# A change to a kernel

A Trainium2 kernel in Tile for eight cores. Each change is traced through the code before it is run; then its result is given, and at the end why.

## The inputs

From the reference program:

~~~python
D_MODEL = 1024
BATCH = 1
SEQ = 1024
DEPTH = 2
GRID_W = 64
N_EVEN = (DEPTH + 1) // 2
N_ODD = DEPTH // 2
EPS = 1e-6
DA_HEADS = 4
DA_HEAD_DIM = 64
DA_WIDTH = DA_HEADS * 2 * DA_HEAD_DIM
Q_BLOCK = 128
T5_BUCKETS = 32
T5_MAX_DIST = 128
LRU_WIDTH = D_MODEL // 2
LRU_BLOCKS = 8
LRU_BLOCK = LRU_WIDTH // LRU_BLOCKS
CONV_W = 4
CONV_PAD = (2, 1)
LRU_C = 8.0
EVEN_IN = 4 * DA_WIDTH + 2 * LRU_WIDTH
EVEN_MIX = DA_WIDTH + LRU_WIDTH
NA_HEADS = 16
NA_HEAD_DIM = 64
NA_WIDTH = NA_HEADS * NA_HEAD_DIM
NA_WIN_R = 8
NA_WIN_C = 16
ODD_IN = 4 * NA_WIDTH
kernel_name = "hybrid_diffattn_rglru_natten_encoder"
_drawn_inputs = setup_float32
def setup_float32(seed: int = 0) -> dict:
    key = jax.random.key(0)
    ks = jax.random.split(key, 24)
    f32 = jnp.float32
    D = D_MODEL
    nrm = lambda k, shape, s: jax.random.normal(k, shape, f32) * s
    a0 = jax.random.uniform(ks[16], (N_EVEN, 2, LRU_WIDTH), f32, 0.9, 0.999)
    p0 = a0 ** (1.0 / LRU_C)
    lru_lambda = jnp.log(p0) - jnp.log1p(-p0)
    return {
        "x": nrm(ks[0], (BATCH, SEQ, D), 1.0),
        "c": nrm(ks[1], (BATCH, D), 1.0),
        "ada_w": nrm(ks[2], (DEPTH, D, 3 * D), 0.5 * D ** -0.5),
        "ada_b": nrm(ks[3], (DEPTH, 3 * D), 0.01),
        "norm_g": 1.0 + nrm(ks[4], (DEPTH, D), 0.02),
        "final_g": 1.0 + nrm(ks[5], (D,), 0.02),
        "t5_table": nrm(ks[6], (DA_HEADS, T5_BUCKETS), 0.5),
        "even_w_in": nrm(ks[7], (N_EVEN, D, EVEN_IN), D ** -0.5),
        "even_w_out": nrm(ks[8], (N_EVEN, EVEN_MIX, D), EVEN_MIX ** -0.5),
        "da_lam": nrm(ks[9], (N_EVEN, 4, DA_HEAD_DIM), 0.1),
        "da_subln_g": 1.0 + nrm(ks[10], (N_EVEN, 2 * DA_HEAD_DIM), 0.02),
        "lru_conv_w": nrm(ks[11], (N_EVEN, CONV_W, LRU_WIDTH), CONV_W ** -0.5),
        "lru_conv_b": nrm(ks[12], (N_EVEN, LRU_WIDTH), 0.01),
        "lru_w_a": nrm(ks[13], (N_EVEN, 2, LRU_BLOCKS, LRU_BLOCK, LRU_BLOCK), LRU_BLOCK ** -0.5),
        "lru_b_a": nrm(ks[14], (N_EVEN, 2, LRU_WIDTH), 0.01),
        "lru_w_x": nrm(ks[15], (N_EVEN, 2, LRU_BLOCKS, LRU_BLOCK, LRU_BLOCK), LRU_BLOCK ** -0.5),
        "lru_b_x": nrm(ks[17], (N_EVEN, 2, LRU_WIDTH), 0.01),
        "lru_lambda": lru_lambda,
        "odd_w_in": nrm(ks[18], (N_ODD, D, ODD_IN), D ** -0.5),
        "odd_w_out": nrm(ks[19], (N_ODD, NA_WIDTH, D), NA_WIDTH ** -0.5),
        "na_rpb": nrm(ks[20], (N_ODD, NA_HEADS, 2 * NA_WIN_R - 1, 2 * NA_WIN_C - 1), 0.3),
    }
def setup_float32(seed=0):
    import zlib
    import numpy as np
    out = dict(_drawn_inputs(seed))
    spreads = {}
    factors = {'norm_g': 5.652,
     't5_table': 6.088,
     'da_lam': 8.0,
     'da_subln_g': 8.0,
     'lru_conv_b': 4.292,
     'lru_b_a': 8.0,
     'lru_b_x': 8.0,
     'na_rpb': 7.455}
    for name, (base, spread) in spreads.items():
        noise = np.random.default_rng([zlib.crc32(name.encode()), seed]).standard_normal(out[name].shape)
        drawn = base * np.exp(spread * noise) if base else spread * noise
        out[name] = __import__('jax').numpy.asarray(drawn.astype(out[name].dtype))
    for name, factor in factors.items():
        out[name] = (out[name] * factor).astype(out[name].dtype)
    return out
def setup_inputs():
    return {k: jnp.asarray(v).astype(jnp.bfloat16) for k, v in setup_float32(0).items()}
~~~

## The kernel

This version passes the check below.

~~~python
import numpy as np
import ml_dtypes
import concourse.bass as bass
from concourse import mybir
BF = mybir.dt.bfloat16
HF = mybir.dt.float16
F32 = mybir.dt.float32
A = mybir.AluOpType
AF = mybir.ActivationFunctionType
X = mybir.AxisListType.X
ALL = ("core_a", "core_b", "hbm")
GROUPS = [list(range(8))]
EPS = 1e-6
NEG = -1.0e30
def input_shard_spec():
    return {
        "x": (None, ALL, None),
        "ada_w": (None, None, ALL),
        "ada_b": (None, ALL),
        "lru_conv_w": (None, None, ALL),
        "lru_conv_b": (None, ALL),
        "lru_w_a": (None, None, ALL, None, None),
        "lru_w_x": (None, None, ALL, None, None),
        "lru_b_a": (None, None, ALL),
        "lru_b_x": (None, None, ALL),
        "lru_lambda": (None, None, ALL),
    }
def _bucket(rel):
    nb, max_exact = 16, 8
    n = np.abs(rel)
    nf = np.maximum(n, 1).astype(np.float32)
    large = max_exact + (
        np.log(nf / np.float32(max_exact)) / np.float32(np.log(128 / max_exact)) * np.float32(nb - max_exact)
    ).astype(np.int32)
    large = np.minimum(large, nb - 1)
    return np.where(rel > 0, nb, 0) + np.where(n < max_exact, n, large)
def _constants():
    bf = ml_dtypes.bfloat16
    onehot = np.zeros((32, 2048), np.float32)
    rel = np.arange(2047) - 1023
    onehot[_bucket(rel), np.arange(2047)] = 1.0
    p = 127 - np.arange(128)
    rl, c = p // 16, p % 16
    masks = []
    for rh in range(2):
        r = 8 * rh + rl
        rs = np.clip(r - 4, 0, 8)
        kr = 4 * rh + np.arange(12)
        rok = (kr[None] >= rs[:, None]) & (kr[None] < rs[:, None] + 8)
        for cb, c0, w in ((0, 8, 24), (1, 0, 32), (3, 0, 24)):
            qc = 16 * cb + c
            st = np.clip(qc - 8, 0, 48)
            kc = 16 * cb - 8 + c0 + np.arange(w)
            cok = (kc[None] >= st[:, None]) & (kc[None] < st[:, None] + 16)
            masks.append(np.where(rok[:, :, None] & cok[:, None, :], 0.0, NEG).reshape(128, -1))
    ident = np.eye(128, dtype=np.float32)
    packed = np.concatenate([ident, ident[::-1]], axis=1)
    return onehot.astype(bf), packed.astype(np.float16), np.concatenate(masks, axis=1).astype(bf)
def kernel(tc, ins, outs):
    _body(tc, ins, outs, None)
def _body(tc, ins, outs, dbg):
    nc = tc.nc
    with (
        tc.sbuf_pool(name="sb", bufs=1) as sb,
        tc.sbuf_pool(name="wk", bufs=2) as wk,
        tc.psum_pool(name="ps", bufs=2) as ps,
        tc.tile_pool(name="dr", bufs=1, space=bass.MemoryType.DRAM) as dr,
    ):
        E = mybir.EngineType
        with tc.manual_schedule(engines={E.PE, E.Activation}):
            _emit(tc, nc, ins, outs, sb, wk, ps, dr, dbg or (lambda *a: None))
def _emit(tc, nc, ins, outs, sb, wk, ps, dr, dbg):
    oh_np, pk_np, mk_np = _constants()
    oh_d = nc.inline_tensor(oh_np, name="c_onehot")
    pk_d = nc.inline_tensor(pk_np, name="c_packed")
    mk_d = nc.inline_tensor(mk_np, name="c_masks")
    SYNC = mybir.DependencyInfo(mybir.DependencyClass.Sync, mybir.DependencyReason.DATA)
    def pp(shape, dt=F32, name="pp"):
        return ps.tile(shape, dt, name=name, tag="pp", bufs=2)
    def ps2(shape, dt=F32, name="S"):
        return ps.tile(shape, dt, name=name, tag="S", bufs=2)
    def ps1(shape, dt=F32, name="PT"):
        return ps.tile(shape, dt, name=name, tag="PT", bufs=2)
    def load(out, in_, gate=None, eng=None):
        d = (eng or nc.sync).dma_start(out=out, in_=in_)
        if gate is not None:
            tc.add_manual_dep(d.ins, gate.ins.name, SYNC)
        return d
    def warm(n):
        w = ps1([128, 512], name="warm")
        for _ in range(n):
            nc.tensor.matmul(w[:], lhsT=onesb[:], rhs=xrow[:, 0:512], start=True, stop=True)
    nc.scalar.preload_act_table_set("exp_and_others")
    xrow = sb.tile([128, 1024], BF, name="xrow")
    load(xrow[:], ins["x"][0])
    vra = sb.tile([30, 128], BF, name="vra")
    vrb = sb.tile([10, 128], BF, name="vrb")
    nc.vector.memset(vrb[:], 0.0)
    wab = sb.tile([128, 2, 128], BF, name="wab")
    nc.vector.memset(wab[:], 0.0)
    load(vra[0:8, :], ins["c"][0].rearrange("(r f) -> r f", f=128), eng=nc.scalar)
    pk = sb.tile([128, 256], HF, name="pk")
    load(pk[:], pk_d[:, :])
    ident = pk[:, 0:128]
    flip = pk[:, 128:256]
    ada0 = sb.tile([128, 8, 384], BF, name="ada0", tag="ada0")
    ada0_src = ins["ada_w"][0].rearrange("(k p) f -> p k f", p=128)
    load(ada0[:, 0:4], ada0_src[:, 0:4])
    load(vra[8:24, :], ins["norm_g"][:, :].rearrange("l (r f) -> (l r) f", f=128), eng=nc.scalar)
    load(ada0[:, 4:8], ada0_src[:, 4:8])
    load(vra[24:30, :], ins["ada_b"][:, :].rearrange("l (r f) -> (l r) f", f=128), eng=nc.scalar)
    dalam = sb.tile([128, 4, 64], BF, name="dalam")
    load(vrb[2:6, 0:64], ins["lru_conv_w"][0], eng=nc.gpsimd)
    for d in range(2):
        sl = slice(d * 64, (d + 1) * 64)
        load(vrb[1:2, sl], ins["lru_conv_b"][0:1, :], eng=nc.gpsimd)
    load(vrb[7:8, :], ins["lru_b_a"][0].rearrange("d c -> (d c)").unsqueeze(0), eng=nc.gpsimd)
    load(vrb[8:9, :], ins["lru_b_x"][0].rearrange("d c -> (d c)").unsqueeze(0), eng=nc.gpsimd)
    pid_sp = nc.sync.partition_id()
    h_sp = pid_sp // 2
    m_sp = pid_sp % 2
    W0 = sb.tile([128, 8, 640], BF, name="W0", tag="W0")
    win0 = ins["even_w_in"][0].rearrange("(k p) (j c) -> p k j c", p=128, c=512)
    def load_w0(j, gate=None):
        load(W0[:, :, j * 128:(j + 1) * 128], win0[:, :, j, bass.ds(h_sp * 128, 128)], gate)
    t5c = sb.tile([32, 1], BF, name="t5c")
    onehot = sb.tile([32, 2048], BF, name="onehot", tag="oh")
    load(t5c[:], ins["t5_table"][bass.ds(h_sp, 1), :].rearrange("o b -> b o"))
    load(onehot[:], oh_d[:, :])
    load_w0(1)
    load(W0[:, :, 512:576], win0[:, :, 4, bass.ds(pid_sp * 64, 64)])
    load(W0[:, :, 576:640], win0[:, :, 5, bass.ds(pid_sp * 64, 64)])
    mhalf = sb.tile([128, 8], F32, name="mhalf")
    nc.vector.memset(mhalf[:], -0.5)
    ones = sb.tile([128, 128], HF, name="ones")
    nc.vector.memset(ones[:], 1.0)
    onesb = sb.tile([128, 128], BF, name="onesb")
    nc.vector.memset(onesb[:], 1.0)
    cst = sb.tile([128, 3], F32, name="cst")
    nc.vector.memset(cst[:, 0:1], 1.0)
    nc.vector.memset(cst[:, 1:2], float(np.log(0.25)))
    nc.vector.memset(cst[:, 2:3], EPS)
    xpad = sb.tile([64, 1027], HF, name="xpad")
    nc.vector.memset(xpad[:, 0:2], 0.0)
    nc.vector.memset(xpad[:, 1026:1027], 0.0)
    RP = 768
    rz = sb.tile([2, RP], BF, name="rz")
    nc.vector.memset(rz[:], 0.0)
    def rstd_col(ssq, n, cols, name):
        ms = wk.tile([128, cols], F32, name=name + "_ms", tag="rs_ms")
        nc.vector.tensor_scalar(ms[:], ssq, 1.0 / n, EPS, A.mult, A.add)
        r = wk.tile([128, cols], F32, name=name, tag="rs_r")
        nc.gpsimd.tensor_tensor(r[:], ms[:], mhalf[:, 0:cols], A.pow)
        return r
    junk = sb.tile([128, 1024], BF, name="junk")
    identb = sb.tile([128, 128], BF, name="identb")
    nc.vector.tensor_copy(identb[:], ident)
    ssq0 = wk.tile([128, 2], F32, name="ssq0")
    nc.scalar.activation(junk[:, 0:512], xrow[:, 0:512], AF.Square, accum_out=ssq0[:, 0:1])
    load(vrb[9:10, :], ins["lru_lambda"][0].rearrange("d c -> (d c)").unsqueeze(0), eng=nc.scalar)
    load(vrb[0:1, :], ins["da_subln_g"][0:1, :], eng=nc.scalar)
    load(dalam[:].rearrange("p a b -> p (a b)"),
         ins["da_lam"][:, :, :].rearrange("o a b -> o (a b)").to_broadcast([128, 256]), eng=nc.scalar)
    junk2 = sb.tile([128, 512], BF, name="junk2")
    nc.vector.tensor_tensor_reduce(junk2[:], xrow[:, 512:1024], xrow[:, 512:1024], 1.0, 0.0, A.mult, A.add,
                                   accum_out=ssq0[:, 1:2])
    sst = wk.tile([128, 1], F32, name="sst")
    nc.vector.tensor_tensor(sst[:], ssq0[:, 0:1], ssq0[:, 1:2], A.add)
    r0 = rstd_col(sst[:], 1024, 1, "rstd0")
    pv = pp([128, 30], BF, name="pv")
    nc.tensor.transpose(pv[:], vra[:], identb[0:30, 0:30])
    vc = sb.tile([128, 30], F32, name="vc")
    nc.vector.tensor_copy(vc[:], pv[:])
    th = wk.tile([128, 8], F32, name="th")
    nc.scalar.activation(th[:], vc[:, 0:8], AF.Tanh, scale=0.5)
    xh = sb.tile([128, 1024], HF, name="xh", tag="xh")
    for q in range(2):
        nc.vector.tensor_scalar(xh[:, q * 512:(q + 1) * 512], xrow[:, q * 512:(q + 1) * 512], r0[:], None, A.mult)
    cact = sb.tile([128, 8, 2], BF, name="cact")
    def c_act():
        nc.vector.scalar_tensor_tensor(th[:], th[:], 1.0, vc[:, 0:8], A.add, A.mult)
        nc.vector.tensor_scalar(th[:], th[:], 0.5, None, A.mult)
        nc.vector.tensor_copy(cact[:, :, 0], th[:])
        nc.vector.tensor_tensor(cact[:, :, 1], th[:], cact[:, :, 0], A.subtract)
    def mods_mm(l, ada):
        pm = (pp if l == 0 else ps1)([128, 3, 2], name="pm")
        for b in range(3):
            for k in range(8):
                nc.tensor.matmul(pm[:, b, :], lhsT=ada[:, k, b * 128:(b + 1) * 128], rhs=cact[:, k, :],
                                 start=(k == 0), stop=(k == 7))
        mod = sb.tile([128, 3], F32, name=f"mod{l}")
        nc.vector.tensor_tensor(mod[:], pm[:, :, 0], vc[:, 24 + 3 * l:27 + 3 * l], A.add)
        nc.vector.tensor_tensor(mod[:], pm[:, :, 1], mod[:], A.add)
        return mod
    def amul_of(l, modall):
        mf = modall[:].rearrange("p a b -> p (a b)")
        amul = sb.tile([128, 8], F32, name=f"amul{l}")
        nc.vector.scalar_tensor_tensor(amul[:], mf[:, 8:16], 1.0, vc[:, 8 + 8 * l:16 + 8 * l], A.add, A.mult)
        return mf, amul
    hs0 = sb.tile([128, 2, 8, 64], HF, name="hs0", tag="hs")
    hT = sb.tile([128, 2, 8, 512], HF, name="hT", tag="hbuf")
    modall0 = sb.tile([128, 8, 3], F32, name="modall0")
    with tc.collective(replica_groups=GROUPS, shared_outs=[hT[:], modall0[:]], sems=3) as cc:
        xps = []
        for q in range(2):
            xp = pp([128, 4, 128], HF, name="xhT")
            for k in range(4):
                kk = 4 * q + k
                nc.tensor.transpose(xp[:, k, :], xh[:, kk * 128:(kk + 1) * 128], ident)
            xps.append(xp)
        for c in range(2):
            for q in range(2):
                dst = hs0[:, c, 4 * q:4 * q + 4, :].rearrange("p k (r t) -> p k r t", r=2)
                src = xps[q][:].rearrange("p k (r c t) -> p c k r t", r=2, c=2)[:, c]
                if q == 0:
                    sent = nc.vector.tensor_copy(dst, src)
                else:
                    nc.scalar.copy(dst, src)
        c_act()
        def bc(c):
            return cc.remote_dma_broadcast_einops(hT[:, c], hs0[:, c].rearrange("p k t -> p (k t)"), remote_sem=cc.sems[c],
                                                  repeat="R p f -> S p R f")
        incs = [bc(0)]
        mod0 = mods_mm(0, ada0)
        inc2 = cc.remote_dma_broadcast_einops(modall0[:], mod0[:], remote_sem=cc.sems[2], repeat="R p f -> S p R f")
        incs.append(bc(1))
        cc.wait_inc(cc.sems[0], incs[0], acquire=[hT[:, 0]])
        cc.wait_inc(cc.sems[2], inc2, acquire=[modall0[:]])
        cc.wait_inc(cc.sems[1], incs[1], acquire=[hT[:, 1]])
    load_w0(0, sent)
    load_w0(3, sent)
    for d in range(2):
        sl = slice(d * 64, (d + 1) * 64)
        load(wab[sl, 0, sl], ins["lru_w_a"][0, d, 0])
        load(wab[sl, 1, sl], ins["lru_w_x"][0, d, 0])
    pvb = ps1([128, 10], BF, name="pvb")
    nc.tensor.transpose(pvb[:], vrb[:], identb[0:10, 0:10])
    vb = sb.tile([128, 10], F32, name="vb")
    nc.vector.tensor_copy(vb[:], pvb[:])
    ls = wk.tile([128, 2], F32, name="ls")
    for d in range(2):
        nc.vector.tensor_tensor_reduce(junk[:, 0:64], dalam[:, 2 * d, :], dalam[:, 2 * d + 1, :], 1.0, 0.0, A.mult, A.add,
                                       accum_out=ls[:, d:d + 1])
    hb = sb.tile([128, 2], F32, name="hb")
    nc.vector.tensor_scalar(hb[:], vb[:, 7:9], 0.5, None, A.mult)
    subl = sb.tile([128, 1], F32, name="subl")
    nc.vector.tensor_scalar(subl[:], vb[:, 0:1], 0.4, None, A.mult)
    dw = sb.tile([64, 4, 64], HF, name="dw")
    for j in range(4):
        nc.vector.tensor_scalar(dw[:, j, :], ident[0:64, 0:64], vb[0:64, 2 + j:3 + j], None, A.mult)
    nc.scalar.preload_act_table_set("natural_log_exp_and_others")
    le = wk.tile([128, 2], F32, name="le")
    nc.scalar.activation(le[:], ls[:], AF.Exp)
    spa = wk.tile([128, 1], F32, name="spa")
    nc.vector.tensor_scalar(spa[:], vb[:, 9:10], -1.0, None, A.mult)
    nc.vector.tensor_tensor(spa[:], spa[:], vb[:, 9:10], A.min)
    spt = wk.tile([128, 1], F32, name="spt")
    nc.scalar.activation(spt[:], spa[:], AF.Exp)
    spl = wk.tile([128, 1], F32, name="spl")
    nc.scalar.activation(spl[:], spt[:], AF.Ln, bias=cst[:, 0:1])
    nc.scalar.preload_act_table_set("exp_and_others")
    neglam = sb.tile([128, 1], F32, name="neglam")
    nc.vector.scalar_tensor_tensor(neglam[:], le[:, 1:2], -0.2, le[:, 0:1], A.add, A.subtract)
    spm = wk.tile([128, 1], F32, name="spm")
    nc.vector.tensor_scalar(spm[:], vb[:, 9:10], 0.0, None, A.min)
    sp4 = sb.tile([128, 2], F32, name="sp4")
    nc.vector.tensor_tensor(spl[:], spl[:], spm[:], A.subtract)
    nc.vector.tensor_scalar(sp4[:, 0:1], spl[:], -4.0, None, A.mult)
    nc.vector.tensor_scalar(sp4[:, 1:2], spl[:], -8.0, None, A.mult)
    pt5 = ps1([128, 16], name="pt5")
    for q in range(16):
        nc.tensor.matmul(pt5[:, q:q + 1], lhsT=onehot[:, q::16], rhs=t5c[:], start=True, stop=True)
    trow = sb.tile([128, 16], BF, name="trow")
    nc.vector.tensor_copy(trow[:], pt5[:])
    td = dr.tile([1, 2112], BF, name="td")
    load(td[0:1, bass.ds(m_sp * 64, 2048)].rearrange("o (p q) -> (o p) q", q=16), trow[:])
    xTp = ps2([128, 8, 128], BF, name="xTp")
    for k in range(8):
        nc.tensor.transpose(xTp[:, k, :], xrow[:, k * 128:(k + 1) * 128], identb[:])
    xT = sb.tile([128, 8, 128], BF, name="xT")
    nc.scalar.copy(xT[:], xTp[:])
    warm(8)
    mf0, amul0 = amul_of(0, modall0)
    aff = []
    def affine(c):
        for k in range(8):
            t = hT[:, c, :, k * 64:(k + 1) * 64]
            aff.append(nc.vector.tensor_scalar(t, t, amul0[:, k:k + 1], mf0[:, k:k + 1], A.mult, A.add))
    def proj(c, wsl, tag=pp):
        p = tag([128, 512], name="pj")
        for k in range(8):
            nc.tensor.matmul(p[:].rearrange("p (r t) -> p r t", t=64), lhsT=W0[:, k, wsl],
                             rhs=hT[:, c, :, k * 64:(k + 1) * 64], start=(k == 0), stop=(k == 7))
        return p
    pid_pe = nc.tensor.partition_id()
    m_pe = pid_pe % 2
    hTm = hT[:].rearrange("p c r (k m t) -> p c r k m t", m=2, t=32)
    def proj_m(c, wsl, tag=pp):
        p = tag([128, 256], name="pj")
        for k in range(8):
            nc.tensor.matmul(p[:].rearrange("p (r t) -> p r t", t=32), lhsT=W0[:, k, wsl],
                             rhs=hTm[:, c, :, k, bass.ds(m_pe, 1), :], start=(k == 0), stop=(k == 7))
        return p
    kT = sb.tile([128, 16, 2, 32], HF, name="kT")
    vT = sb.tile([128, 16, 2, 32], HF, name="vT")
    qT = sb.tile([128, 4, 128], HF, name="qT")
    sga = sb.tile([128, 512], HF, name="sga")
    tga = sb.tile([128, 512], F32, name="tga", tag="tga")
    sgb = sb.tile([128, 16, 2, 32], HF, name="sgb")
    tgb = sb.tile([128, 16, 2, 32], F32, name="tgb", tag="ta")
    def proj_k(c):
        p = proj(c, slice(128, 256))
        nc.scalar.copy(kT[:, :, c, :], p[:].rearrange("p (r t) -> p r t", t=32))
    def proj_v(c):
        p = proj(c, slice(256, 384))
        nc.vector.tensor_copy(vT[:, :, c, :], p[:].rearrange("p (r t) -> p r t", t=32))
    def proj_q(c):
        p = proj_m(c, slice(0, 128))
        nc.vector.tensor_scalar(qT[:, 2 * c:2 * c + 2, ::-1], p[:].rearrange("p (b i) -> p b i", i=128), 0.125, None, A.mult)
    def proj_ga(c):
        sl = slice(c * 256, (c + 1) * 256)
        p = proj_m(c, slice(384, 512))
        nc.scalar.activation(tga[:, sl], p[:], AF.Tanh, scale=0.5)
        nc.vector.scalar_tensor_tensor(sga[:, sl], tga[:, sl], 1.0, p[:], A.add, A.mult)
    def proj_xg(c):
        p = proj(c, slice(512, 640))
        pr = p[:].rearrange("p (r t) -> p r t", t=32)
        nc.vector.tensor_copy(xpad[:, 2:1026].rearrange("p (r c t) -> p r c t", c=2, t=32)[:, :, c, :], pr[0:64])
        nc.scalar.activation(tgb[64:128, :, c, :], pr[64:128], AF.Tanh, scale=0.5)
        nc.vector.scalar_tensor_tensor(sgb[64:128, :, c, :], tgb[64:128, :, c, :], 1.0, pr[64:128], A.add, A.mult)
    st = {}
    def att_S(b):
        tiles = []
        for mm in range(2):
            S = ps2([128, 1024])
            lo, hi = mm * 64, (mm + 1) * 64
            for n in range(2):
                nc.tensor.matmul(S[:, n * 512:(n + 1) * 512], lhsT=qT[lo:hi, b, :],
                                 rhs=kT[lo:hi].rearrange("p a b c -> p (a b c)")[:, n * 512:(n + 1) * 512],
                                 start=True, stop=True)
            tiles.append(S)
        st[b] = dict(S=tiles, nS=[], nmx=[], P=[], sm=[], D=[])
        for mm in range(2):
            nS = wk.tile([128, 1024], F32, name="nS", tag="nS")
            nmx = wk.tile([128, 1], F32, name="nmx", tag="nmx", bufs=4)
            x0 = 544 - 512 * (b % 2) - 32 * (b // 2)
            nc.vector.tensor_tensor_reduce(nS[:], tiles[mm][:], G[:, x0:x0 + 1024], -1.0, 3.0e38, A.add, A.min,
                                           accum_out=nmx[:])
            st[b]["nS"].append(nS)
            st[b]["nmx"].append(nmx)
    def att_exp(b, mm):
        P = wk.tile([128, 1024], HF, name="P", tag="P", bufs=4)
        sm = wk.tile([128, 1], F32, name="sm", tag="sm", bufs=4)
        nc.scalar.activation(P[:], st[b]["nS"][mm][:], AF.Exp, bias=st[b]["nmx"][mm][:], scale=-1.0, accum_out=sm[:])
        rr = wk.tile([128, 1], F32, name="rr", tag="rr", bufs=4)
        nc.vector.reciprocal(rr[:], sm[:])
        D = wk.tile([128, 128], HF, name="D", tag="D", bufs=4)
        if mm == 0:
            nc.vector.tensor_scalar(D[:], flip, rr[:], None, A.mult)
        else:
            nc.vector.tensor_scalar(D[:], flip, rr[:], neglam[:], A.mult, A.mult)
        st[b]["P"].append(P)
        st[b]["D"].append(D)
    def att_PT(b):
        PT = wk.tile([128, 8, 128], HF, name="PTs", tag="PTs", bufs=3)
        for q in range(2):
            pt = ps1([128, 4, 128], name="pt")
            for j in range(4):
                kb = 4 * q + j
                for mm in range(2):
                    nc.tensor.matmul(pt[:, j, :], lhsT=st[b]["P"][mm][:, kb * 128:(kb + 1) * 128], rhs=st[b]["D"][mm][:],
                                     start=(mm == 0), stop=(mm == 1))
            if q == 0:
                nc.scalar.copy(PT[:, 0:4, :], pt[:])
            else:
                nc.vector.tensor_copy(PT[:, 4:8, :], pt[:])
        st[b]["PT"] = PT
    def att_AV(b):
        O = pp([128, 128], name="O")
        for kb in range(8):
            nc.tensor.matmul(O[:], lhsT=st[b]["PT"][:, kb, :], rhs=V[:, kb, :], start=(kb == 0), stop=(kb == 7))
        st[b]["O"] = O
    def att_norm(b):
        O = st[b]["O"]
        osq = wk.tile([128, 128], F32, name="osq")
        oss = wk.tile([128, 1], F32, name="oss")
        nc.scalar.activation(osq[:], O[:], AF.Square, accum_out=oss[:])
        nc.scalar.activation(oss[:], oss[:], AF.Ln, bias=cst[:, 2:3], scale=1.0 / 128)
        nc.scalar.activation(oss[:], oss[:], AF.Exp, scale=-0.5)
        On = wk.tile([128, 128], HF, name="On")
        nc.scalar.mul(On[:], O[:], oss[:])
        st[b]["On"] = On
    def att_out(b):
        OT = pp([128, 128], HF, name="OT")
        nc.tensor.transpose(OT[:], st[b]["On"][:], ident)
        c, g = b // 2, b % 2
        nc.vector.scalar_tensor_tensor(asends[c][:, 4 * g:4 * g + 4, :].rearrange("p a b -> p (a b)"), OT[:], subl[:],
                                       sga[:, b * 128:(b + 1) * 128], A.mult, A.mult)
    asends = [sb.tile([128, 8, 32], HF, name=f"asend{c}") for c in range(2)]
    G = sb.tile([128, 1568], BF, name="G")
    for j in range(4):
        load(G[32 * j:32 * (j + 1), :], bass.AP(td[:].tensor, 64 + 128 * j, [[1, 32], [1, 1568]]))
    load(rz[:, 132:132 + 465], ins["na_rpb"][0].rearrange("h a b -> h (a b)")[bass.ds(pid_sp * 2, 2), :])
    rpd = dr.tile([2, RP], BF, name="rpd")
    affine(0)
    proj_k(0)
    proj_xg(0)
    proj_q(0)
    proj_ga(0)
    affine(1)
    gate = aff[8]
    load_w0(2, gate)
    load(rpd[:], rz[:])
    ada1 = sb.tile([128, 8, 384], BF, name="ada1", tag="ada1")
    load(ada1[:], ins["ada_w"][1].rearrange("(k p) f -> p k f", p=128), gate)
    wo0b = sb.tile([128, 4, 1024], BF, name="wo0b")
    wb_src = ins["even_w_out"][0, 512:1024, :].rearrange("(r two p) f -> two p r f", p=64, two=2)
    load(wo0b[64:128], wb_src[0], gate)
    load(wo0b[0:64], wb_src[1], gate)
    wo0a = sb.tile([128, 4, 1024], BF, name="wo0a", tag="ada0")
    load(wo0a[:], ins["even_w_out"][0, 0:512, :].rearrange("(h p) f -> p h f", p=128), gate)
    G1 = sb.tile([128, 2, 500], BF, name="G1")
    mk = sb.tile([128, 1920], BF, name="mk", tag="oh")
    load(mk[:], mk_d[:, :], gate)
    fgb = sb.tile([128, 512], BF, name="fgb")
    for n in range(2):
        load(fgb[64 * n:64 * n + 64, :], ins["final_g"][512 * n:512 * n + 512].unsqueeze(0).to_broadcast([64, 512]), gate)
    for rl in range(8):
        load(G1[16 * rl:16 * rl + 16], bass.AP(rpd[:].tensor, 31 * rl, [[1, 16], [RP, 2], [1, 500]]))
    proj_xg(1)
    proj_k(1)
    xc = sb.tile([128, 1024], HF, name="xc")
    for n in range(2):
        p = ps1([128, 512], name="pcv")
        for j in range(4):
            nc.tensor.matmul(p[0:64, :], lhsT=dw[:, j, :], rhs=xpad[:, n * 512 + j:n * 512 + j + 512],
                             start=(j == 0), stop=(j == 3))
            s0 = 1023 - n * 512 + j
            src = xpad[:, s0 - 511:s0 + 1]
            rev = bass.AP(src.tensor, src.offset + 511, [src.ap[0], [-1, 512]])
            nc.tensor.matmul(p[64:128, :], lhsT=dw[:, j, :], rhs=rev, start=(j == 0), stop=(j == 3))
        nc.scalar.activation(xc[:, n * 512:(n + 1) * 512], p[:], AF.Identity, bias=vb[:, 1:2])
    proj_q(1)
    att_S(0)
    ta = sb.tile([128, 1024], F32, name="ta", tag="ta")
    tx = sb.tile([128, 1024], F32, name="tx", tag="tx")
    for n in range(2):
        sl = slice(n * 512, (n + 1) * 512)
        p = ps1([128, 512], name="pz")
        nc.tensor.matmul(p[:], lhsT=wab[:, 0, :], rhs=xc[:, sl], start=True, stop=True)
        nc.scalar.activation(ta[:, sl], p[:], AF.Tanh, bias=hb[:, 0:1], scale=0.5)
        p = ps1([128, 512], name="pz")
        nc.tensor.matmul(p[:], lhsT=wab[:, 1, :], rhs=xc[:, sl], start=True, stop=True)
        nc.scalar.activation(tx[:, sl], p[:], AF.Tanh, bias=hb[:, 1:2], scale=0.5)
    proj_ga(1)
    mod1 = mods_mm(1, ada1)
    att_exp(0, 0)
    att_exp(0, 1)
    aa = sb.tile([128, 1024], F32, name="aa", tag="aa")
    nc.scalar.activation(aa[:], ta[:], AF.Exp, bias=sp4[:, 0:1], scale=sp4[:, 0:1])
    a2 = sb.tile([128, 1024], F32, name="a2", tag="sq")
    nc.scalar.activation(a2[:], ta[:], AF.Exp, bias=sp4[:, 1:2], scale=sp4[:, 1:2])
    nc.vector.tensor_scalar(a2[:], a2[:], 0.9999999, None, A.min)
    uu = sb.tile([128, 1024], F32, name="uu", tag="uu")
    nc.vector.scalar_tensor_tensor(uu[:], tx[:], 1.0, xc[:], A.add, A.mult)
    att_S(1)
    nc.scalar.preload_act_table_set("natural_log_exp_and_others")
    mu = sb.tile([128, 1024], F32, name="mu", tag="mu")
    nc.scalar.activation(mu[:], a2[:], AF.Ln, bias=cst[:, 0:1], scale=-1.0)
    nc.scalar.activation(mu[:], mu[:], AF.Exp, bias=cst[:, 1:2], scale=0.5)
    nc.vector.tensor_tensor(uu[:], uu[:], mu[:], A.mult)
    hh = sb.tile([128, 1024], HF, name="hh")
    nc.vector.tensor_tensor_scan(hh[:], aa[:], uu[:], 0.0, A.mult, A.add)
    att_exp(1, 0)
    proj_v(0)
    att_PT(0)
    att_exp(1, 1)
    proj_v(1)
    V = sb.tile([128, 8, 128], HF, name="V")
    vp = ps1([128, 8, 128], HF, name="vp")
    vTf = vT[:].rearrange("p a b c -> p (a b c)")
    for r in range(8):
        nc.tensor.transpose(vp[:, r, :], vTf[:, r * 128:(r + 1) * 128], ident)
    nc.vector.tensor_copy(V[:], vp[:])
    bsend = sb.tile([128, 1024], HF, name="bsend")
    mixb = sb.tile([128, 8, 128], HF, name="mixb")
    mixas = [sb.tile([128, 8, 32], HF, name=f"mixa{c}") for c in range(2)]
    modall1 = sb.tile([128, 8, 3], F32, name="modall1")
    mixc = sb.tile([128, 4, 128], HF, name="mixc")
    W1 = sb.tile([128, 8, 4, 128], BF, name="W1", tag="ada1")
    win1 = ins["odd_w_in"][0].rearrange("(k p) (j c) -> p k j c", p=128, c=1024)
    x1T = sb.tile([128, 2, 8, 64], F32, name="x1T", tag="sq")
    x1b = sb.tile([128, 2, 8, 64], HF, name="x1b", tag="xh")
    hs1 = sb.tile([128, 2, 8, 64], HF, name="hs1", tag="hs")
    h1 = sb.tile([128, 2, 8, 512], HF, name="h1", tag="hbuf")
    wo1 = []
    def lru_tail():
        for n in range(2):
            p = pp([128, 512], name="ph")
            nc.tensor.matmul(p[64:128, :], lhsT=ident[:, 0:64], rhs=hh[:, n * 512:(n + 1) * 512], start=True, stop=False)
            s0 = 1023 - n * 512
            src = hh[:, s0 - 511:s0 + 1]
            rev = bass.AP(src.tensor, src.offset + 511, [src.ap[0], [-1, 512]])
            nc.tensor.matmul(p[64:128, :], lhsT=ident[:, 64:128], rhs=rev, start=False, stop=True)
            nc.vector.tensor_tensor(bsend[64:128, n * 512:(n + 1) * 512], p[64:128, :],
                                    sgb[64:128].rearrange("p a b c -> p (a b c)")[:, n * 512:(n + 1) * 512], A.mult)
    with tc.collective(replica_groups=GROUPS, shared_outs=[mixb[64:128], mixas[0][:], mixas[1][:], modall1[:], h1[:]],
                       sems=6) as cc:
        att_S(2)
        att_exp(2, 0)
        lru_tail()
        inc = cc.remote_dma_broadcast_einops(mixb[64:128], bsend[64:128].rearrange("p (s f) -> p s f", s=8),
                                             remote_sem=cc.sems[0], rearrange="R p S f -> S p R f")
        cc.wait_inc(cc.sems[0], inc, acquire=[mixb[64:128]])
        mb_src = mixb[64:128].rearrange("p (r two) f -> p two r f", two=2)
        load(mixc[0:64], mb_src[:, 1])
        nc.gpsimd.tensor_copy(mixc[64:128], mb_src[:, 0])
        mixcv = mixc[:].rearrange("p r (a c t) -> p r c a t", a=2, c=2)
        def send_a(c):
            i = cc.remote_dma_broadcast_einops(mixas[c][:], asends[c][:], remote_sem=cc.sems[1 + c], rearrange="R p S f -> S p R f")
            cc.wait_inc(cc.sems[1 + c], i, acquire=[mixas[c][:]])
        ys = {}
        def l0_mm(c, part):
            if part == 0:
                ys[c] = [pp([128, 4, 64], name="yT") for _ in range(2)]
                for blk in range(8):
                    for r in range(4):
                        nc.tensor.matmul(ys[c][blk // 4][:, blk % 4, :].rearrange("p (a t) -> p a t", a=2),
                                         lhsT=wo0b[:, r, blk * 128:(blk + 1) * 128], rhs=mixcv[:, r, c],
                                         start=(blk % 4 == 0 and r == 0), stop=False, skip_group_check=True)
                return
            for blk in range(8):
                y = ys[c][blk // 4][:, blk % 4, :]
                for h in range(4):
                    nc.tensor.matmul(y, lhsT=wo0a[:, h, blk * 128:(blk + 1) * 128],
                                     rhs=mixas[c][:, 2 * h:2 * h + 2, :].rearrange("p a b -> p (a b)"),
                                     start=False, stop=(h == 3), skip_group_check=True)
            for blk in range(8):
                y = ys[c][blk // 4][:, blk % 4, :]
                nc.vector.scalar_tensor_tensor(x1T[:, c, blk, :].rearrange("p (a t) -> p a t", a=2),
                                               y.rearrange("p (a t) -> p a t", a=2), mf0[:, 16 + blk:17 + blk],
                                               xT[:, blk, :].rearrange("p (a c t) -> p c a t", a=2, c=2)[:, c], A.mult, A.add)
        sqss = {}
        def l0_sq(c):
            sqss[c] = wk.tile([128, 8, 64], BF, name="sqs")
            for q in range(2):
                nc.scalar.activation(sqss[c][:, 4 * q:4 * q + 4], x1T[:, c, 4 * q:4 * q + 4], AF.Square)
        def l0_fin(c):
            pss = ps1([128, 64], name="pss")
            for blk in range(8):
                nc.tensor.matmul(pss[:], lhsT=onesb[:], rhs=sqss[c][:, blk, :], start=(blk == 0), stop=(blk == 7))
            rb = wk.tile([128, 64], F32, name="rb")
            nc.scalar.activation(rb[:], pss[:], AF.Ln, bias=cst[:, 2:3], scale=1.0 / 1024)
            nc.scalar.activation(rb[:], rb[:], AF.Exp, scale=-0.5)
            for k in range(8):
                last = nc.vector.scalar_tensor_tensor(hs1[:, c, k, :], x1T[:, c, k, :], amul1[:, k:k + 1], rb[:], A.mult, A.mult)
            i = cc.remote_dma_broadcast_einops(h1[:, c], hs1[:, c].rearrange("p k t -> p (k t)"), remote_sem=cc.sems[4 + c],
                                               repeat="R p f -> S p R f")
            cc.wait_inc(cc.sems[4 + c], i, acquire=[h1[:, c]])
            return last
        att_PT(1)
        att_exp(2, 1)
        att_AV(0)
        att_norm(0)
        att_S(3)
        att_AV(1)
        att_norm(1)
        att_exp(3, 0)
        inc2 = cc.remote_dma_broadcast_einops(modall1[:], mod1[:], remote_sem=cc.sems[3], repeat="R p f -> S p R f")
        cc.wait_inc(cc.sems[3], inc2, acquire=[modall1[:]])
        att_out(0)
        att_out(1)
        send_a(0)
        dbg("asend0", asends[0][:])
        att_exp(3, 1)
        att_PT(2)
        att_AV(2)
        att_norm(2)
        att_PT(3)
        mf1, amul1 = amul_of(1, modall1)
        for j in (1, 0, 2, 3):
            load(W1[:, :, j, :], win1[:, :, j, bass.ds(pid_sp * 128, 128)])
        wo1h = []
        for q, t in enumerate(("W0", "wo1b")):
            w = sb.tile([128, 4, 1024], BF, name=f"wo1{q}", tag=t)
            load(w[:], ins["odd_w_out"][0, q * 512:(q + 1) * 512, :].rearrange("(r p) f -> p r f", p=128), gate)
            wo1h.append(w)
        wo1 = [wo1h[r // 4][:, r % 4, :] for r in range(8)]
        l0_mm(0, 0)
        l0_mm(0, 1)
        att_AV(3)
        att_norm(3)
        att_out(2)
        l0_sq(0)
        att_out(3)
        send_a(1)
        l0_fin(0)
        sh1 = sb.tile([128, 8, 2], HF, name="sh1")
        nc.vector.tensor_copy(sh1[:, :, 0], mf1[:, 0:8])
        nc.vector.tensor_tensor(sh1[:, :, 1], mf1[:, 0:8], sh1[:, :, 0], A.subtract)
        pb = ps1([128, 4, 2], name="pb")
        for j in range(4):
            for k in range(8):
                nc.tensor.matmul(pb[:, j, :], lhsT=W1[:, k, j, :], rhs=sh1[:, k, :], start=(k == 0), stop=(k == 7))
        bj = sb.tile([128, 6], F32, name="bj")
        nc.vector.tensor_copy(bj[:, 0:4], pb[:, :, 0])
        nc.vector.tensor_tensor(bj[:, 0:4], pb[:, :, 1], bj[:, 0:4], A.add)
        nc.vector.tensor_scalar(bj[:, 4:5], bj[:, 0:1], 0.125, None, A.mult)
        nc.vector.tensor_scalar(bj[:, 5:6], bj[:, 3:4], 0.5, None, A.mult)
        l0_mm(1, 0)
        l0_mm(1, 1)
        l0_sq(1)
        fin = l0_fin(1)
        dbg("asend1", asends[1][:])
        dbg("bsend", bsend[64:128])
        dbg("x1T", x1T[:])
    nc.scalar.preload_act_table_set("exp_and_others")
    dg = sb.tile([128, 8, 128], HF, name="dg", tag="xh2")
    with tc.issue_after(fin.ins):
        for k in range(8):
            nc.vector.tensor_scalar(dg[:, k, :], ident, mf1[:, 16 + k:17 + k], None, A.mult)
    gb = sb.tile([128, 1024], BF, name="gb")
    for n in range(2):
        p = ps1([128, 512], name="pg")
        nc.tensor.matmul(p[:], lhsT=ones[:], rhs=dg[:, 4 * n:4 * n + 4, :].rearrange("p a b -> p (a b)"), start=True, stop=True)
        nc.scalar.copy(gb[:, n * 512:(n + 1) * 512], p[:])
    q1 = sb.tile([128, 4, 256], HF, name="q1")
    k1 = sb.tile([128, 16, 2, 32], HF, name="k1")
    v1 = sb.tile([128, 16, 2, 32], HF, name="v1")
    sg1 = sb.tile([128, 16, 2, 32], HF, name="sg1")
    tg1 = sb.tile([128, 16, 2, 32], F32, name="tg1", tag="tx")
    def proj1(c, j):
        p = pp([128, 512], name="pj1")
        for k in range(8):
            nc.tensor.matmul(p[:].rearrange("p (r t) -> p r t", t=64), lhsT=W1[:, k, j, :],
                             rhs=h1[:, c, :, k * 64:(k + 1) * 64], start=(k == 0), stop=(k == 7))
        pr = p[:].rearrange("p (r t) -> p r t", t=32)
        if j == 0:
            q1b = q1[:]
            q1r = bass.AP(q1b.tensor, q1b.offset + 512 * c + 255, [q1b.ap[0], [-16, 16], [256, 2], [-1, 16]])
            nc.scalar.activation(q1r, pr.rearrange("p r (b t) -> p r b t", t=16), AF.Identity, bias=bj[:, 4:5], scale=0.125)
        elif j == 1:
            nc.scalar.activation(k1[:, :, c, :], pr, AF.Identity, bias=bj[:, 1:2])
        elif j == 2:
            nc.vector.tensor_scalar(v1[:, :, c, :], pr, bj[:, 2:3], None, A.add)
        else:
            nc.scalar.activation(tg1[:, :, c, :], pr, AF.Tanh, bias=bj[:, 5:6], scale=0.5)
            nc.gpsimd.tensor_scalar(tg1[:, :, c, :], tg1[:, :, c, :], 1.0, None, A.add)
            nc.vector.scalar_tensor_tensor(sg1[:, :, c, :], pr, bj[:, 3:4], tg1[:, :, c, :], A.add, A.mult)
    Bm = [[[None] * 3 for _ in range(2)] for _ in range(2)]
    def mask(hh_, rh, ty):
        c0, w = ((8, 24), (0, 32), (0, 24))[ty]
        mo = rh * 960 + (0, 288, 672)[ty]
        bt = sb.tile([128, 12, w], BF, name=f"bm{hh_}{rh}{ty}")
        y0 = 124 - 124 * rh + c0
        src = G1[:, hh_, y0:y0 + 372 - 31 + w]
        src = bass.AP(src.tensor, src.offset, [src.ap[0], [31, 12], [1, w]])
        nc.vector.tensor_tensor(bt[:], src, mk[:, mo:mo + 12 * w].rearrange("p (a b) -> p a b", b=w), A.add)
        Bm[hh_][rh][ty] = bt
    proj1(0, 1)
    proj1(0, 0)
    proj1(0, 2)
    proj1(0, 3)
    with tc.issue_after(fin.ins):
        for ty in range(3):
            for rh in range(2):
                mask(0, rh, ty)
                mask(1, rh, ty)
    proj1(1, 1)
    proj1(1, 0)
    proj1(1, 2)
    for c in range(2):
        nc.scalar.copy(x1b[:, c], x1T[:, c])
    for r in range(8):
        nc.vector.tensor_tensor(wo1[r], wo1[r], gb[:], A.mult)
    k1g = k1[:].rearrange("p r c t -> p r (c t)")
    v1g = v1[:].rearrange("p r c t -> p r (c t)")
    sg1g = sg1[:].rearrange("p r c t -> p r (c t)")
    dbg("q1", q1[:])
    wins = [(0, 24), (8, 32), (24, 32), (40, 24)]
    tiles = [(rh, cb) for cb in range(4) for rh in range(2)]
    nsends = [sb.tile([128, 16, 32], HF, name=f"nsend{c}") for c in range(2)]
    V1 = sb.tile([128, 16, 128], HF, name="V1", tag="aa")
    s1 = {}
    def na_S(i):
        rh, cb = tiles[i]
        w0, w = wins[cb]
        S = ps2([128, 2, 512], name="S1")
        for hd in range(2):
            lo, hi = hd * 64, (hd + 1) * 64
            nc.tensor.matmul(S[:, hd, 0:12 * w], lhsT=q1[lo:hi, cb, (1 - rh) * 128:(2 - rh) * 128],
                             rhs=k1g[lo:hi, 4 * rh:4 * rh + 12, w0:w0 + w], start=True, stop=True)
        s1[i] = dict(S=S, P=[], D=[])
    def na_soft(i):
        rh, cb = tiles[i]
        n = 12 * wins[cb][1]
        ty = (0, 1, 1, 2)[cb]
        S = s1[i]["S"]
        for hd in range(2):
            nS = wk.tile([128, 384], F32, name="nS1", tag="nS")
            nmx = wk.tile([128, 1], F32, name="nmx1", tag="nmx", bufs=4)
            nc.vector.tensor_tensor_reduce(nS[:, 0:n], S[:, hd, 0:n], Bm[hd][rh][ty][:].rearrange("p a b -> p (a b)"),
                                           -1.0, 3.0e38, A.add, A.min, accum_out=nmx[:])
            P = wk.tile([128, 384], HF, name="P1", tag="P", bufs=4)
            sm = wk.tile([128, 1], F32, name="sm1", tag="sm", bufs=4)
            nc.scalar.activation(P[:, 0:n], nS[:, 0:n], AF.Exp, bias=nmx[:], scale=-1.0, accum_out=sm[:])
            rr = wk.tile([128, 1], F32, name="rr1", tag="rr", bufs=4)
            nc.vector.reciprocal(rr[:], sm[:])
            D = wk.tile([128, 128], HF, name="D1", tag="D", bufs=4)
            nc.vector.tensor_scalar(D[:], flip, rr[:], 0.5, A.mult, A.mult)
            s1[i]["P"].append(P)
            s1[i]["D"].append(D)
    def na_PT(i):
        rh, cb = tiles[i]
        ck = 4 * wins[cb][1]
        s1[i]["PT"] = []
        for hd in range(2):
            pt = ps1([128, 3, 128], name="pt1")
            for j in range(3):
                nc.tensor.matmul(pt[0:ck, j, :], lhsT=s1[i]["P"][hd][:, j * ck:(j + 1) * ck], rhs=s1[i]["D"][hd][:],
                                 start=True, stop=True)
            PT = wk.tile([128, 3, 128], HF, name="PT1", tag="PTs", bufs=3)
            if hd == 0:
                nc.scalar.copy(PT[0:ck], pt[0:ck])
            else:
                nc.vector.tensor_copy(PT[0:ck], pt[0:ck])
            s1[i]["PT"].append(PT)
    def na_AV(i):
        rh, cb = tiles[i]
        ck = 4 * wins[cb][1]
        O = pp([128, 128], name="O1")
        for hd in range(2):
            lo, hi = hd * 64, (hd + 1) * 64
            for j in range(3):
                nc.tensor.matmul(O[lo:hi, :], lhsT=V1[0:ck, cb * 4 + rh + j, lo:hi], rhs=s1[i]["PT"][hd][0:ck, j, :],
                                 start=(j == 0), stop=(j == 2))
        cc0 = 16 * (cb % 2)
        nc.vector.tensor_tensor(nsends[cb // 2][:, 8 * rh:8 * rh + 8, cc0:cc0 + 16], O[:].rearrange("p (r c) -> p r c", c=16),
                                sg1g[:, 8 * rh:8 * rh + 8, 16 * cb:16 * cb + 16], A.mult)
    def v_rows(cb):
        w0, w = wins[cb]
        vw = sb.tile([128, 16, w], HF, name=f"vw{cb}")
        nc.vector.tensor_copy(vw[:], v1g[:, :, w0:w0 + w])
        vps = pp([128, 4, 128], HF, name="vps")
        for rg in range(4):
            nc.tensor.transpose(vps[0:4 * w, rg, :], vw[:, 4 * rg:4 * rg + 4, :].rearrange("p a b -> p (a b)"), ident)
        nc.scalar.copy(V1[0:4 * w, cb * 4:cb * 4 + 4, :], vps[0:4 * w])
    pair = sb.tile([128, 128], F32, name="pair")
    for n in range(2):
        nc.vector.tensor_tensor(pair[:, 64 * n:64 * n + 64], ident[:, 0:64], ident[:, 64:128], A.add)
    mixns = [sb.tile([128, 8, 64], HF, name=f"mixn{c}") for c in range(2)]
    every = sb.tile([128, 2, 8, 512], BF, name="every", tag="hbuf")
    ov = outs[0][0].rearrange("(r a c t) (n f) -> c n a t r f", r=8, a=2, c=2, n=2)
    with tc.collective(replica_groups=GROUPS, shared_outs=[mixns[0][:], mixns[1][:], every[:]], sems=4) as cc:
        def send_n(c):
            i = cc.remote_dma_broadcast_einops(mixns[c][:], nsends[c][:].rearrange("p (s a) c -> p s (a c)", s=8),
                                               remote_sem=cc.sems[c], rearrange="R p S f -> S p R f")
            cc.wait_inc(cc.sems[c], i, acquire=[mixns[c][:]])
        def out_mm(c, p2):
            for n in range(2):
                for j in range(4):
                    nc.tensor.matmul(p2[64 * n:64 * n + 64, j * 128:(j + 1) * 128], lhsT=x1b[:, c, 4 * n + j, :], rhs=ident,
                                     start=(j == 0), stop=False, skip_group_check=True)
            for r in range(8):
                for n in range(2):
                    nc.tensor.matmul(p2[64 * n:64 * n + 64, :], lhsT=mixns[c][:, r, :], rhs=wo1[r][:, n * 512:(n + 1) * 512],
                                     start=False, stop=(r == 7), skip_group_check=True)
        def out_norm(c, p2):
            fs = wk.tile([128, 1], F32, name="fs")
            nc.scalar.activation(junk[:, 0:512], p2[:], AF.Square, accum_out=fs[:])
            pf = ps1([128, 1], name="pf")
            nc.tensor.matmul(pf[:], lhsT=pair[:], rhs=fs[:], start=True, stop=True)
            rf = rstd_col(pf[:], 1024, 1, "rf")
            ob = sb.tile([128, 512], BF, name=f"ob{c}")
            nc.vector.scalar_tensor_tensor(ob[:], p2[:], rf[:], fgb[:], A.mult, A.mult)
            i = cc.remote_dma_broadcast_einops(every[:, c], ob[:], remote_sem=cc.sems[2 + c], repeat="R p f -> S p R f")
            cc.wait_inc(cc.sems[2 + c], i, acquire=[every[:, c]])
            for q in range(4):
                n, a = q // 2, q % 2
                (nc.sync if q % 2 else nc.scalar).dma_start(out=ov[c, n, a], in_=every[32 * q:32 * q + 32, c])
        na_S(0)
        na_S(1)
        na_soft(0)
        v_rows(0)
        v_rows(1)
        na_soft(1)
        na_PT(0)
        na_S(2)
        na_soft(2)
        proj1(1, 3)
        na_AV(0)
        for i in range(1, 4):
            na_PT(i)
            na_S(i + 2)
            na_soft(i + 2)
            na_AV(i)
            if i < 3:
                v_rows(i + 1)
        send_n(0)
        na_PT(4)
        na_S(6)
        na_soft(6)
        na_AV(4)
        na_PT(5)
        na_S(7)
        na_soft(7)
        na_AV(5)
        p2 = pp([128, 512], name="p2")
        out_mm(0, p2)
        na_PT(6)
        na_PT(7)
        out_norm(0, p2)
        na_AV(6)
        na_AV(7)
        send_n(1)
        p2 = pp([128, 512], name="p2")
        out_mm(1, p2)
        out_norm(1, p2)
        for c in range(2):
            dbg(f"nsend{c}", nsends[c][:])
~~~

## The check

Each version is built for the chip and then run in the instruction-level simulator with its race detector on. The run must end, and the outputs must be finite and agree with the reference within bounds. A version can fail by a data race, a semaphore race, a deadlock, NaN or inf, wrong values, a read of memory that it has not written, or a refusal by the build. The simulator fills memory that was never written with NaN and refuses most reads of bytes that still belong to an earlier tile. Tile gives a tile its slot at its first write; tiles of one tag take their slots in the order in which the code first writes them, while other ready work may be reordered; a deadlock over slots is found when the kernel is built.

## Change 1, to the kernel above

~~~diff
--- before.py
+++ after.py
@@ -2,6 +2,8 @@
 import ml_dtypes
 import concourse.bass as bass
 from concourse import mybir
+from concourse.libnrt import PhysicalAddress
+from concourse.replica_groups import get_dma_mask_from_physical, logical_to_physical_core_id
 BF = mybir.dt.bfloat16
 HF = mybir.dt.float16
 F32 = mybir.dt.float32
@@ -773,11 +775,22 @@
             rf = rstd_col(pf[:], 1024, 1, "rf")
             ob = sb.tile([128, 512], BF, name=f"ob{c}")
             nc.vector.scalar_tensor_tensor(ob[:], p2[:], rf[:], fgb[:], A.mult, A.mult)
-            i = cc.remote_dma_broadcast_einops(every[:, c], ob[:], remote_sem=cc.sems[2 + c], repeat="R p f -> S p R f")
-            cc.wait_inc(cc.sems[2 + c], i, acquire=[every[:, c]])
-            for q in range(4):
-                n, a = q // 2, q % 2
-                (nc.sync if q % 2 else nc.scalar).dma_start(out=ov[c, n, a], in_=every[32 * q:32 * q + 32, c])
+            gather(cc, c, ob)
+            with tc.If(pid_sp == 0):
+                for q in range(4):
+                    n, a = q // 2, q % 2
+                    nc.sync.dma_start(out=ov[c, n, a], in_=every[32 * q:32 * q + 32, c])
+        def gather(cc, c, ob):
+            for arm in tc.SwitchCoreId([mybir.EngineType.Pool]):
+                base = arm.logical - arm.logical % 8
+                phys = [logical_to_physical_core_id(base + r, arm.node_id_4) for r in range(8)]
+                masks = [get_dma_mask_from_physical(p, phys[0]) for p in phys]
+                to = PhysicalAddress.from_phys(phys[0], node_id=arm.node_id_4)
+                r = arm.logical % 8
+                cc.remote_dma(every[:, c, r, :], ob[:], remote_sem=cc.sems[2 + c], pid=to.pnc, routing_id=to.rid,
+                              dma_engine_mask=masks[r])
+                if r == 0:
+                    cc.wait_inc(cc.sems[2 + c], sum(bin(m).count("1") for m in masks), acquire=[every[:, c]])
         na_S(0)
         na_S(1)
         na_soft(0)
~~~

### Trace

1. Hunks. Hunk 1 imports `PhysicalAddress`, `get_dma_mask_from_physical` and `logical_to_physical_core_id`. Hunk 2, inside `out_norm`, removes the broadcast of `ob` into `every[:, c]` with its `wait_inc` on `cc.sems[2 + c]`. It adds `gather(cc, c, ob)` and places the four output stores under `tc.If(pid_sp == 0)`, all on `nc.sync`. Hunk 3 defines `gather`: a `tc.SwitchCoreId` on Pool, one `cc.remote_dma` per arm into `every[:, c, r, :]`, and a `wait_inc` in the arm `r == 0`. Tiles touched are `every` (tag `hbuf`) and `ob0`/`ob1`. Semaphores touched are `cc.sems[2]` and `cc.sems[3]`. No PSUM bank or shape changes.

2. Names. `gather` is defined after `out_norm` but before the first call `out_norm(0, p2)`, so the closure resolves at call time. `pid_sp` comes from `nc.sync.partition_id()` and is local to `_emit`. Inside `gather`, `r` and `masks` are local. The loop variable `r` in `out_mm` belongs to another function. No name is unbound among those visible. The three imported helpers are not printed, so their signatures cannot be checked.

3. Shapes. `every` is [128, 2, 8, 512] BF, and `every[:, c, r, :]` is [128, 512]. `ob` is [128, 512] BF. Source and destination agree in shape and dtype, so no cast is asked of the transfer. Both are SBUF, which a DMA may reach. The remote address steps partitions only in dim 0, so the partition rule is kept.

4. Destination coverage on core 0. For c=0, arm r=0 writes `every[:, 0, 0]`, r=3 writes `every[:, 0, 3]`, and r=7 writes `every[:, 0, 7]`. The eight cores fill eight disjoint 1 KiB runs per partition. For c=1 the same happens 8 KiB further on. The old broadcast `"R p f -> S p R f"` put sender R at index R of dim 1 after p. The new slice uses r = logical % 8, the same index as long as logical order matches group order `range(8)`. The printed lines suggest that: `base + r` is passed to the mapping.

5. Readback. `ov[c, n, a]` is indexed [t, r, f], and `every[32 * q:32 * q + 32, c]` is [32, 8, 512]. For q=0, n=0 and a=0; for q=3, n=1 and a=1. These lines are unchanged apart from the queue. The four stores per c touch disjoint output regions, so having them all on SP adds no ordering need.

6. Semaphore arithmetic. Does the wait in arm 0 match the increments? `sum(bin(m).count("1") for m in masks)` adds one per enabled engine over all eight senders, core 0 included. The Trainium skill, under "DMA: Bandwidth & Descriptors", says each participating engine's last descriptor is a strongly ordered +1 that lands after that engine's data. With a mask of m engines a sender would give popcount(m). If every mask were 16 wide the total would be 128, and with narrower masks it is smaller on both sides. Sender r uses `masks[r]`, computed from `(phys[r], phys[0])`, and the receiver sums that same list. The two sides agree if `remote_dma` increments by its engine count. That body is not shown, so this rests on the form of the call. Because only the complete total satisfies the wait, no partial completion of one sender can stand in for another.

7. Sharing between rounds. c=0 uses `sems[2]`, c=1 uses `sems[3]`, and `send_n` uses `sems[0]` and `sems[1]`. A fast sender's second transfer cannot count towards the first wait. On cores 1 to 7 nothing increments these semaphores and nothing waits on them, so no wait starves there.

8. Slot of `every`. Its tag `hbuf` was last held by `h1`, which `proj1(1, 3)` still reads inside this collective. Can a remote core write core 0's slot while that read is pending? `every[:]` is still named in `shared_outs`, so the ready signal that peers wait for still covers it. `proj1(1, 3)` stands in PE order before `na_AV(0)` and needs nothing from `every`, so the release is reachable. Moreover, core r's `ob0` depends on `mixns[0]`, which needs core 0's `send_n(0)`. That send follows core 0's `na_AV(3)`, whose matmuls follow `proj1(1, 3)` on PE, where matmuls complete in order. The write therefore comes after the read even apart from the ready signal.

9. Cross-core cycle. Core 0's Pool may block in the arm waiting for seven peers. Peers need, for `ob0`, their own `mixns[0]`, `pf` and the Pool `pow` in `rstd_col`. Those need core 0's `send_n(0)`, on which its own `ob0` also depends through `mixns[0]`. If `send_n(1)` is placed after the blocking arm, peers still send `ob0` without it. If it is placed before, all cores have the same order and its wait is fed by sends that precede it. For c=1 the chain is the same through `mixns[1]`. No cycle forms.

10. Read after receive on core 0. The stores run on SP while the wait runs in a Pool arm. `acquire=[every[:, c]]` marks the whole half as produced by the wait, and the `If` body reads it. The wait exists only in arms with `r == 0`, but the condition `pid_sp == 0` selects the core whose arm holds it when `base` is 0. On cores 1 to 7 the body is skipped, so unwritten `every` bytes are never read there.

11. The `If`. The condition is an SP value and the body holds only SP instructions, so no other engine needs the register. The Activation stores were removed, which also keeps the manually scheduled engines out of the block. Whether `==` on that value yields a runtime condition is not shown in the kernel.

12. Outputs elsewhere. Cores 1 to 7 now write nothing to `outs[0]`. If the comparison covers every core's copy, seven of them stay at the NaN fill. The only printed spec is `input_shard_spec`, and nothing printed says which core's output is taken. The explicit restriction to core 0 is consistent with a single collected copy, but no line establishes it.

13. Source lifetime. `ob0` and `ob1` are separate named tiles in a bufs=1 pool, and no later write touches them. An outstanding remote read cannot meet a rewrite.

14. Weighing. Coverage, semaphore totals, slot hand-over and Pool order all hold on the printed lines. The riskiest new access is core 0's SP read of `every[:, c]`, closed by `cc.wait_inc(..., acquire=[every[:, c]])` over the full sum of masks. The largest remaining doubt is the unwritten output on cores 1 to 7, which would surface as NaN. Next come a builder refusal around the conditional or the switch, and a mismatch in the masked increment count. The forecast is a narrow pass.

Verdict before the run: it passes the check (chance of passing: 56 in 100).

### Result

The version passed the check.

## Why change 1 passed

A near version read memory that it had not written, or went out of bounds:

~~~text
concourse.bass_interp.WorkerFailure: Worker process crashed during simulation: 2 (exit code 1), 3 (exit code 1), 4 (exit code 1), 5 (exit code 1), 6 (exit code 1), 7 (exit code 1), 8 (exit code 1)
Worker 2 raised RuntimeError: Attempt to read data for sbuf tensor every_1253 (id: 187) accessed memory that's potentially conflicting with
- h1_656 (line 497, id: 113)
(The other workers' errors are in this exception's `raised`, and on stderr.)
~~~

From that version to this one:

~~~diff
--- before.py
+++ after.py
@@ -777,7 +777,8 @@
             nc.vector.scalar_tensor_tensor(ob[:], p2[:], rf[:], fgb[:], A.mult, A.mult)
             gather(cc, c, ob)
-            for q in range(4):
-                n, a = q // 2, q % 2
-                (nc.sync if q % 2 else nc.scalar).dma_start(out=ov[c, n, a], in_=every[32 * q:32 * q + 32, c])
+            with tc.If(pid_sp == 0):
+                for q in range(4):
+                    n, a = q // 2, q % 2
+                    nc.sync.dma_start(out=ov[c, n, a], in_=every[32 * q:32 * q + 32, c])
         def gather(cc, c, ob):
             for arm in tc.SwitchCoreId([mybir.EngineType.Pool]):
~~~

The place most easily broken is the read of `every`. Only core 0 now receives it: each `cc.remote_dma(every[:, c, r, :], ob[:], ...)` goes to `phys[0]`. On the seven other cores nothing fills `every`, whose tag `hbuf` puts it on the slot `h1` held.

The near version stored `every[32 * q:32 * q + 32, c]` on every core. Seven workers, 2 to 8, crashed; the printed one names `every_1253` as conflicting with `h1_656`, bytes still belonging to the earlier tile. Worker 1, likely core 0, is absent from the list. The line that keeps this version right is `with tc.If(pid_sp == 0):`, which skips those reads where no data arrives.

On core 0, `acquire=[every[:, c]]` makes the later stores wait. The wait is declared, not executed, in the arm `r == 0`. By the tools' rule, a dependent after the join waits for the largest total over the arms, here the sum over all eight masks, so each c waits for all eight senders. `sems[2]` and `sems[3]` keep the two rounds apart. The deciding rule, that most reads of another tile's bytes are refused, comes from the check and the message.

On a chip. No chip run of this version is shown, and a pass in the simulator leaves that open.

The trace in hindsight. The forecast was right. Step 10 decided it: on the other cores "the body is skipped, so unwritten `every` bytes are never read there", which the near run bears out.

Step 9 is false in "Core 0's Pool may block in the arm waiting for seven peers": `cc.wait_inc` on `cc.sems[2 + c]` without `block_collective=True` executes nothing and holds no engine; later accesses to `every[:, c]` wait. Its result, no cycle, stands. Step 10 makes the same mistake in "the wait runs in a Pool arm": nothing runs there, and the stores on SP wait for the announced count themselves.

Step 7 is false in "On cores 1 to 7 nothing increments these semaphores and nothing waits on them". The arms announce different totals, so the join pads the count of the other arms up to the largest, and every announced count is waited for at the end of the kernel. The padding supplies that count on cores 1 to 7, so its result, that no wait starves there, stands.

Step 1 speaks of three hunks; the printed diff has two, and `gather` is defined in the second.

Step 6 rested on the unseen body of `remote_dma`, step 3 on its operand handling, step 8 on unseen ready signals, and step 11 left the condition open. The pass settles for the simulator that the masks' sum matches, that the condition builds, and, for step 12, that outputs unwritten on cores 1 to 7 do not fail the check.

To carry over. When a broadcast becomes a gather to one core, check that every later read of the destination is confined to that core and stands behind an acquire covering all senders' increments.
